# A change to a kernel

A Trainium2 kernel in raw Bass. Each change is traced through the code before it is run; then its result is given, and at the end why.

## The inputs

From the reference program:

~~~python
D_MODEL = 2048
BATCH = 1
SEQ = 256
DEPTH = 2
N_A_LAYERS = DEPTH // 2
N_B_LAYERS = DEPTH - N_A_LAYERS
SSM_WIDTH = D_MODEL // 2
SSM_GROUP = 16
SSM_GROUPS = SSM_WIDTH // SSM_GROUP
SSM_STATE = 64
DT_MIN = 0.001
DT_MAX = 0.1
N_HEADS = 16
HEAD_DIM = 128
N_KV_HEADS = 4
HEADS_PER_KV = N_HEADS // N_KV_HEADS
ATTN_WIDTH = N_HEADS * HEAD_DIM
KV_WIDTH = N_KV_HEADS * HEAD_DIM
N_BRANCH = 3
CMP_BLOCK = 32
CMP_STRIDE = 16
SEL_BLOCK = 64
N_SELECT = 16
WINDOW = 512
Q_BLOCK = 64
B_IN_WIDTH = ATTN_WIDTH * (1 + N_BRANCH) + N_BRANCH * N_HEADS
LN_EPS = 1e-5
DEEPNORM_ALPHA = (2 * DEPTH) ** 0.25
DEEPNORM_BETA = (8 * DEPTH) ** -0.25
MASK_VALUE = -1e30
FORCE_SCORE = 1e6
DEPTH_2 = 1
DIFF_WIDTH = D_MODEL // 2
SB_WIDTH = D_MODEL - DIFF_WIDTH
DIFF_QK_DIM = 64
DIFF_V_DIM = 2 * DIFF_QK_DIM
DIFF_HEADS = DIFF_WIDTH // DIFF_V_DIM
SB_HEAD_DIM = 128
SB_HEADS = SB_WIDTH // SB_HEAD_DIM
D_FF = 4 * D_MODEL
ROPE_THETA = 500000.0
ROPE_FRACTION_DEN = 4
BLOCK_Q = 128
def setup_inputs(seed=0):
    out = dict(first_inputs(seed))
    for name, value in second_inputs(seed + 1).items():
        if name != "x":
            out[name + "_2"] = value
    return out
def setup_inputs(seed=0):
    import zlib
    import numpy as np
    out = dict(_drawn_inputs(seed))
    spreads = {}
    factors = {'a_lam_re': 64.0,
     'a_b_re': 3.596,
     'a_b_im': 3.661,
     'a_c_re': 3.674,
     'a_c_im': 3.496,
     'a_b_glu': 38.178,
     'cmp_pos_k': 61.542,
     'cmp_pos_v': 8.0,
     'lambda_q1_2': 8.0,
     'lambda_k1_2': 8.0}
    for name, (base, spread) in spreads.items():
        noise = np.random.default_rng([zlib.crc32(name.encode()), seed]).standard_normal(out[name].shape)
        drawn = base * np.exp(spread * noise) if base else spread * noise
        out[name] = jnp.asarray(drawn.astype(out[name].dtype))
    for name, factor in factors.items():
        out[name] = (out[name] * factor).astype(out[name].dtype)
    return out
~~~

## The kernel

This version passes the check below. Parts that the changes do not touch are left out, as marked.

~~~python
import math
import numpy as np
import concourse.bass as bass
from concourse import mybir
F32 = mybir.dt.float32
F32R = mybir.dt.float32r
ALU = mybir.AluOpType
ACT = mybir.ActivationFunctionType
AX_X = mybir.AxisListType.X
P = 128
TOK = 256
NT = TOK // P
DM = 2048
KT = DM // P
COLS = 512
# ... lines 16 to 21 left out
PH, NB = 4, TOK // 4
QST = NST // 4
HEADS, KVH, HD = 16, 4, 128
NCMP, CSTRIDE, CBLOCK = 15, 16, 32
# ... lines 26 to 32 left out
PI_A = 6.28125
PI_B = float(np.float32(TWO_PI - PI_A - (TWO_PI - PI_A) % (2.0 ** -20)))
PI_C = float(np.float32(TWO_PI - PI_A - PI_B))
NEG, BIG = -1e30, 3e38
# ... lines 37 to 43 stand in the diff
G_BOUT, G_QKV, G_WOUT, G_MLP = 32, 36, 48, 52
N_UNITS = 82
LAST_ROOT, LAST_TILE = 6, 3
OUT_ORDER = ([(c, k) for c in range(2) for k in range(6)] + [(c, k) for k in (6, 7) for c in range(2)]
# ... lines 48 to 52 left out
ROTARY_AT = [(1, 6), (1, 7), (2, 1), (2, 3), (7, 3), (7, 7), (8, 3), (8, 5)]
PARTNER = [(r + 8) % 16 if r < 16 else r for r in range(32)]
PORTIONS = [(0, 0, 4), (0, 4, 4), (1, 0, 2), (1, 2, 2), (1, 4, 4), (0, 8, 4), (1, 8, 4), (0, 12, 4), (1, 12, 4)]
class Steps:
    def __init__(self, eng, sem):
        self.eng, self.sem, self.base, self.n = eng, sem, 0, 0
    def inc(self, ins):
        ins.then_inc(self.sem, 1)
        self.n += 1
        return self.base + self.n
    def wait(self, value=None):
        self.eng.wait_ge(self.sem, self.base + self.n if value is None else value)
    def link(self, ins):
        self.inc(ins)
        self.wait()
_CONST = {}
_at = 0
for _name, _width in [("ident", P), ("steps", 16), ("causal", 3 * P), ("strict", P), ("later", P), ("ones", P),
                      ("cos", TOK), ("sin", TOK), ("cmp_bias", NT * 16), ("cmp_valid", NT * 16)]:
# ... lines 72 to 78 left out
        at, width = _CONST[name]
        c[:, at:at + width] = value.reshape(P, width)
    row, col = np.arange(P)[:, None], np.arange(P)[None, :]
# ... lines 82 to 103 left out
def build(nc, ins, out):
# ... lines 105 to 110 left out
    def sem(name):
        return ctx.enter_context(nc.semaphore(name))
    K1 = 1024
    RAW = at("raw", [P, SLOTS, 2, COLS], F32, base)
# ... lines 115 to 118 left out
    X = at("x_rows", [P, NT, DM], F32, base + 96 * K1)
# ... lines 120 to 132 left out
    END = 207 * K1 + 500
# ... lines 134 to 136 left out
    PT = small("param_cols", [P, 2, P])
    TMP = small("transposed_tmp", [P, 2, 2, TOK])
    def const(name):
        a, w = _CONST[name]
        return CST[:, a:a + w]
    ID = const("ident")
# ... lines 143 to 149 left out
    TINY = small("tiny", [P, 2])
    MS = small("mean_squares", [P, 8])
    HNC = small("head_gains", [P, 2])
    ssm = region(157 * K1, END)
    UT = ssm("u_cols", [P, CB, PH, NB])
    YT = ssm("y_cols", [P, CB, TOK])
# ... lines 156 to 160 left out
    KD = ssm("tap_blocks", [P, 2, 3, P])
# ... lines 162 to 167 left out
    UP = [at(f"u_phases{i}", [P, QST, NB], F32, placed["y_cols"] + (4 + 2 * i) * K1) for i in range(2)]
# ... lines 169 to 174 left out
    core = region(112 * K1, 144 * K1)
    BT = core("b_rows", [P, QST, 2, P])
    BU = core("block_inputs", [P, 2, QST, NB])
    T1 = core("products_a", [P, 2, QST * NB])
    T2 = core("products_b", [P, 2, QST * NB])
# ... lines 180 to 190 stand in the diff
    KVS = comp("kv_sums", [P, 10, COLS])
    KVC = at("kv_cmp", [P, 2, 2, CSTRIDE, TOK // CSTRIDE, 2, KVH], F32R, base + 112 * K1)
    GB = comp("gain_bias_half", [P, 2, DM // 2])
    HS = comp("cmp_rows", [P, 2, P])
    HC = comp("cmp_hidden", [P, 2, 16, KVH])
    W2 = comp("cmp_w2", [P, 2, HD])
    nsa = region(kv_end, END)
    OB = nsa("branch_out", [P, 3, NT, COLS])
    ZB = nsa("z_tmp", [P, NT, COLS])
# ... lines 200 to 212 stand in the diff
           at("gate_w_low", [P, KT, GATES], F32R, base + kv_end + 6 * K1)]
    HN = at("normed_rows", [P, NT, DM], F32, base + 173 * K1)
    GB2 = at("gain_bias", [P, 2, DM], F32, base + 181 * K1)
    SQR = at("row_squares_out", [P, COLS], F32, base + 203 * K1)
    att = region(157 * K1, END)
    DQ = att("diff_q_cols", [P, 4, TOK])
    DK = att("diff_k_halves", [P, 2, 4, TOK])
    DV = att("diff_v_rows", [P, NT, COLS])
    SQ = att("sb_q_cols", [P, 4, TOK])
    SK = att("sb_k_cols", [P, 4, TOK])
    SV = att("sb_v_rows", [P, NT, COLS])
# ... lines 224 to 230 left out
    SM = att("head_small", [P, 2, 24])
    RR = att("root_columns", [P, TOK])
    KR = att("diff_k_cols", [P, 4, TOK])
# ... lines 234 to 240 left out
    ACC = [ctx.enter_context(nc.psum_tensor(f"acc{i}", [P, NT, COLS], F32)) for i in range(2)]
    BANKS = [ctx.enter_context(nc.psum_tensor(f"banks{i}", [P, 2, COLS], F32)) for i in range(2)]
    BK = [BANKS[i // 2][:, i % 2, :] for i in range(4)]
# ... lines 244 to 249 left out
    act_part = sem("act_part")
# ... lines 251 to 277 left out
    comp_full, comp_act, comp_dve = sem("comp_full"), sem("comp_act"), sem("comp_dve")
    gate_split, gate_full, gate_tanh = sem("gate_split"), sem("gate_full"), sem("gate_tanh")
    gw_in = sem("gw_in")
    s_full, nm_ready, p_ready = sem("s_full"), sem("nm_ready"), sem("p_ready")
    t_full, pt_ready, o_full, o_read = sem("t_full"), sem("pt_ready"), sem("o_full"), sem("o_read")
# ... lines 283 to 306 left out
    C_FILL, Q_FILL = 0, 2
# ... lines 308 to 321 left out
    def _(sp):
        def slot(unit, s, src, view=None):
# ... lines 324 to 327 left out
            dst = RAW[:, s, :, :] if view is None else view
            sp.dma_start(dst, src).then_inc(raw_in[s], 16)
        def unit_wide(unit, w, col0, row0=0):
# ... lines 331 to 350 left out
        def u_phases(q):
# ... lines 352 to 356 left out
            for k in range(PH):
                for s4 in range(4):
                    dst = UP[q % 2].rearrange("p (b s) n -> p b s n", b=2)[32 * k:32 * k + 32, :, s4, :]
                    sp.dma_start(dst, UT[32 * s4:32 * s4 + 32, 2 * q:2 * q + 2, PH - 1 - k, :]).then_inc(u_in[q - 1], 16)
# ... lines 361 to 374 left out
        for u, c in enumerate(KV_COL):
# ... lines 376 to 378 left out
            for s in range(SLOTS):
                w1 = ins["cmp_w1_k" if s < 4 else "cmp_w1_v"]
                src = w1[bass.ds(1024 * (s % 4), 1024), :].rearrange("(i d) e -> d i e", d=HD)
# ... lines 382 to 407 left out
    def _(pe):
        def tick(tau, s, mode, pair, kt, start, stop, xh, xl):
            k = s % SPLIT
            pe.wait_ge(lo_ready, tau + 1)
            for j in range(2):
                first, last = start and j == 0, stop and j == 1
                for n, (xa, wa) in enumerate(((xh, WH), (xh, WL), (xl, WH))):
# ... lines 415 to 418 left out
                    else:
                        for m in range(4):
                            ins_ = nc.tensor.matmul(ACC[pair][:, m // 2, (m % 2) * TOK:(m % 2 + 1) * TOK],
                                                    wa[:, k, j, m * P:(m + 1) * P], xa[:, kt + j, :],
                                                    start=first and n == 0 and m % 2 == 0, stop=last and n == 2,
                                                    skip_group_check=True)
            ins_.then_inc(slot_used, 1)
        def gemm(unit, group, mode, xh=XH, xl=XL, ready=None, extras=None, s0=0, s1=SLOTS, kt0=0, parity=None):
# ... lines 427 to 450 left out
        def tile_turn(first, n, rows=0):
# ... lines 452 to 468 left out
        def transposes(first, rows, ready=None, i0=0, i1=8):
# ... lines 470 to 484 left out
        def whole_tick(s):
            pe.wait_ge(raw_in[s], 16)
            pe.wait_ge(tr_tmp, TR_X + s + 1)
            for j in range(2):
                kt = 2 * s + j
                for m in range(4):
                    ins_ = nc.tensor.matmul(ACC[0][:, m // 2, (m % 2) * TOK:(m % 2 + 1) * TOK], RAW[:, s, j, m * P:(m + 1) * P],
                                            XF[kt // 8][:, kt % 8, :], start=kt == 0 and m % 2 == 0, stop=kt == KT - 1,
                                            skip_group_check=True)
# ... lines 494 to 506 left out
        def c_turn(n):
            bank = ring(C_FILL + n)
# ... lines 509 to 519 left out
        def b_turn(q):
            pe.wait_ge(bb_spread, q + 1)
            for n in range(4):
                bank = ring(b_fill(q, n))
# ... lines 524 to 527 left out
        def u_turn():
            bank = ring(u_fill())
# ... lines 530 to 536 left out
        def bu(q):
# ... lines 538 to 542 left out
            for ri in range(2):
                bank = ring(bu_fill(q, ri))
# ... lines 545 to 548 left out
        def taps(q):
            pe.wait_ge(cx_first, q + 1)
            pe.wait_ge(cx_spread, q + 1)
            bank = ring(tap_fill(q))
# ... lines 553 to 660 left out
        pe.wait_ge(comp_dve, 2)
        for kv_ in range(2):
            for s4 in range(4):
                s = 4 * kv_ + s4
                pe.wait_ge(lo_ready, (U_KV + 3) * SLOTS + s + 1)
# ... lines 666 to 696 left out
        pe.wait_ge(comp_dve, 3)
# ... lines 698 to 705 left out
        nc.tensor.transpose(BK[2][:, P:P + 32], PR[0:32, 1, :], ID[0:32, 0:32])
        for t in range(NT):
            ins_ = nc.tensor.transpose(BK[2][:, t * GATES:(t + 1) * GATES], GT[0:GATES, t * P:(t + 1) * P], ID[0:GATES, 0:GATES])
        ins_.then_inc(gate_full, 1)
        def rows_turn(g):
            pe.wait_ge(rows_ready, g + 1)
            for i in range(2):
                for j in range(2):
                    for t in range(NT):
                        h = 2 * i + j
                        ins_ = nc.tensor.transpose(BK[i][:, (j * NT + t) * P:(j * NT + t + 1) * P],
                                                   YB[:, t, h * P:(h + 1) * P], ID)
                ins_.then_inc(tr_full, 1)
        def group(g, more):
            def scores(n):
                if n == 0:
                    pe.wait_ge(acc_free, g * 4 + (G_NSA + 1))
                if n < 2:
# ... lines 724 to 749 stand in the diff
                ins_.then_inc(t_full, 1)
            def values(n):
# ... lines 752 to 763 stand in the diff
                ins_.then_inc(o_full, 1)
            for j in range(3):
                def attend(s, j=j):
                    i = 8 * j + s
                    if 2 <= i < 12:
# ... lines 769 to 775 stand in the diff
                gemm(g * 4 + (U_NSA + 4), g * 4 + (G_NSA + 4), "cols", parity=0)
            if more:
                rows_turn(g)
        for g in range(4):
            group(g, g < 3)
# ... lines 781 to 793 left out
        def root_columns():
            pe.wait_ge(root_diag, 1)
            for t_ in range(NT):
                ins_ = nc.tensor.matmul(BK[3][:, t_ * P:(t_ + 1) * P], const("ones"), RD[:, t_, :], start=True, stop=True)
            ins_.then_inc(root_cols, 1)
        def diff_scores(n):
# ... lines 800 to 808 left out
            for m in range(2):
                for t in range(NT):
                    lo, w = (0, P) if t == 0 else (P, TOK)
# ... lines 812 to 833 left out
        def head_turn(order, turned):
            pe.wait_ge(on_dve, order + 1)
            bank = BK[3] if order % 8 < 4 else BK[2]
# ... lines 837 to 851 left out
        def sb_sums(n):
# ... lines 853 to 857 left out
            nc.tensor.matmul(BK[1][:, P:TOK], const("ones"), c[:, TOK:384], start=False, stop=True,
                             skip_group_check=True).then_inc(sb_summed, 1)
# ... lines 860 to 918 left out
        def wide(unit, free, pairs, ready=None, extras=None):
# ... lines 920 to 956 left out
    def _(act):
# ... lines 958 to 968 left out
        def unit(base_=0, first=None, extras=None, ticks=SLOTS):
            for s in range(ticks):
                high(base_)
                if s == 0 and first is not None:
                    first()
                if extras is not None:
                    extras(s)
# ... lines 976 to 986 left out
        for dst, src in rows:
# ... lines 988 to 1007 left out
        def c_copy(n):
            bank = filled(C_FILL + n)
# ... lines 1010 to 1041 left out
        def b_copy(q):
            for n in range(4):
                bank = filled(b_fill(q, n))
# ... lines 1045 to 1047 left out
        def u_turned():
            bank = filled(u_fill())
            nc.scalar.activation(UP[0][:, :, :].rearrange("p s n -> p (s n)"), bank[:, :], ACT.Copy).then_inc(ring_read, 1)
        def bu_copy(q):
            if q:
                act.wait_ge(inputs_read, q)
            for ri in range(2):
                bank = filled(bu_fill(q, ri))
                nc.scalar.activation(BU[:, ri, :, :].rearrange("p s n -> p (s n)"), bank[:, :], ACT.Copy).then_inc(ring_read, 1)
        def taps_copy(q):
            bank = filled(tap_fill(q))
# ... lines 1059 to 1062 left out
            for s4 in range(4):
                h = slice(32 * s4, 32 * s4 + 32)
                dst = KD.rearrange("p b d c -> p (b d) c")[h, :, 32 * s4:32 * s4 + 32]
# ... lines 1066 to 1073 left out
        def decay(q):
            if q >= 2:
                act.wait_ge(scanned, q - 1)
            nc.scalar.activation(DECAY[:, q % 2, :, 1:NB], SP[:, 6, 8 * q:8 * q + 8].unsqueeze(2).to_broadcast([P, QST, NB - 1]),
                                 ACT.Copy).then_inc(decay_ready, 1)
# ... lines 1079 to 1086 left out
        def z_epilogue(zu):
            for b in range(2):
                if b == 0:
                    done(SLOTS * (zu + 3))
                nc.scalar.activation(ZT[:, 4 * zu + 2 * b:4 * zu + 2 * b + 2, :].rearrange("p m t -> p (m t)"),
                                     ACC[zu][:, b, :], ACT.Tanh, scale=0.5).then_inc(act_part, 1)
# ... lines 1093 to 1095 left out
        def beside(tau):
            if tau == 0:
                params_copy(1, 1)
                act.wait_ge(params_done, 1)
                nc.scalar.activation(SP[:, 0, :], PT[:, 1, 64:96], ACT.Exp).then_inc(tab_act, 1)
# ... lines 1101 to 1103 left out
            if tau == 1:
                act.wait_ge(tab_dve, 1)
                nc.scalar.activation(SP[:, 1, :], SP[:, 3, :], ACT.Exp)
                nc.scalar.activation(SP[:, 6, :], SP[:, 3, :], ACT.Exp, scale=float(PH)).then_inc(tab_act, 1)
            if tau == 2:
                act.wait_ge(tab_dve, 2)
                nc.scalar.activation(SP[:, 4:6, :], SP[:, 4:6, :], ACT.Sin, scale=SINK).then_inc(tab_act, 1)
# ... lines 1111 to 1124 left out
            if tau == 5:
                act.wait_ge(tab_dve, 3)
                nc.scalar.activation(BASE[:, :, :, :], BASE[:, :, :, :], ACT.Sin, scale=SINK).then_inc(tab_act, 1)
# ... lines 1128 to 1195 left out
        for c in range(2):
# ... lines 1197 to 1199 left out
            for m in range(4):
                bias = PT[:, 0, 72 + 4 * c + m:73 + 4 * c + m]
                if c == 0 and m == 0:
                    act.wait_ge(glu_bias, 1)
                nc.scalar.activation(ACC[c][:, m // 2, (m % 2) * TOK:(m % 2 + 1) * TOK], ACC[c][:, m // 2, (m % 2) * TOK:(m % 2 + 1) * TOK],
                                     ACT.Tanh, scale=0.5, bias=bias).then_inc(act_part, 1)
# ... lines 1206 to 1208 left out
        def tile_turned(first, m, row, gain, bias):
# ... lines 1210 to 1213 left out
            for kt in range(k0, k0 + width):
                j = kt - k0
                ins_ = nc.scalar.activation(TMP[:, m % 2, :, :].rearrange("p j t -> p (j t)")[:, j * P:(j + 1) * P],
                                            BK[k0 // 4][:, kt % 4 * P:(kt % 4 + 1) * P], ACT.Identity,
                                            scale=PT[:, row, gain + kt:gain + kt + 1], bias=PT[:, row, bias + kt:bias + kt + 1])
            ins_.then_inc(tr_tmp, 1)
        for m in range(9):
            tile_turned(TR_X1, m, 0, 0, 16)
            if m in (4, 6, 7):
# ... lines 1223 to 1229 stand in the diff
            for k in range(4):
                b, half = divmod(k, 2)
                if k < 3:
                    act.wait_ge(kv_added, 3 * n + k + 1)
                else:
                    act.wait_ge(acc_free, G_KV + n + 1)
                nc.scalar.activation(KVC[:, n, half, :, :, 0, 2 * b:2 * b + 2].rearrange("p i n h -> p h n i"),
                                     KVS[:, 4 * n + k, :].rearrange("p (h n i) -> p h n i", h=2, i=CSTRIDE), ACT.Copy).then_inc(kv_high, 1)
# ... lines 1238 to 1244 stand in the diff
                nc.scalar.activation(KVS[0:8 * NCMP, 8 + kv_, 0:2 * P], BK[kv_][0:8 * NCMP, 0:2 * P], ACT.Copy).then_inc(comp_act, 1)
        def comp_hidden(s):
            if s != 2:
                return
            act.wait_ge(comp_turned, 1)
            for i in range(2):
                nc.scalar.activation(HC[:, i, 0:NCMP, :].rearrange("p n h -> p (n h)"), BK[2][:, 64 * i:64 * i + NCMP * KVH],
                                     ACT.Gelu_apprx_tanh).then_inc(comp_act, 1)
        unit(first=comp_rows, extras=comp_hidden)
        unit(first=lambda: half_copy(U_KV + 4, G_KV + 3, VS[:, 0, :]))
        unit(first=lambda: half_copy(U_KV + 5, G_KV + 4, flat(KW[:, 0:2, :])))
        unit(first=lambda: half_copy(U_KV + 6, G_KV + 5, VW[:, 0, :]))
        act.wait_ge(gate_full, 1)
        nc.scalar.activation(GT[0:GATES, :], BK[3][0:GATES, 0:TOK], ACT.Tanh, scale=0.5).then_inc(gate_tanh, 1)
        def rows_copy(g):
            for i in range(2):
                m = g * 2 + (TR_Y + i)
                act.wait_ge(tr_full, m + 1)
                act.wait_ge(split_done, m - 1)
                nc.scalar.activation(TMP[:, i, :, :], BK[i].rearrange("p (j t) -> p j t", j=2)[:, :, :], ACT.Copy).then_inc(tr_tmp, 1)
        def group(g, more, base_):
            def probs(n):
# ... lines 1267 to 1286 stand in the diff
                act.wait_ge(slot_used, g * 32 + SLOTS * (U_NSA + 2 + j))
                if j:
                    act.wait_ge(z_used, g * 3 + j)
                for t in range(NT):
                    nc.scalar.activation(ZB[:, t, :], ACC[(1 + j) % 2][:, t, :], ACT.Tanh, scale=0.5).then_inc(z_tanh, 1)
# ... lines 1292 to 1307 left out
        def q_epilogue(g):
            act.wait_ge(slot_used, g * 32 + SLOTS * (U_NSA + 5))
            nc.scalar.activation(flat(QT[:, 0:2, :]), ACC[0][:, 0, :], ACT.Copy, scale=HD ** -0.5).then_inc(act_part, 1)
        done(SLOTS * (U_NSA + 1))
        nc.scalar.activation(flat(QT[:, 0:2, :]), ACC[0][:, 0, :], ACT.Copy, scale=HD ** -0.5).then_inc(act_part, 1)
# ... lines 1313 to 1332 left out
        def lambda_powers():
            act.wait_ge(lam_dve, 1)
            nc.scalar.activation(LSM[:, 0:2], LSM[:, 0:2], ACT.Exp).then_inc(lam_act, 1)
        def raw_epilogue(n):
            unit_ = U_QKV + [0, 1, 6, 7][n]
            dst = (DQ, KR)[n % 2]
# ... lines 1339 to 1341 left out
            for b in range(2):
                nc.scalar.activation(flat(dst[:, 2 * b:2 * b + 2, :]), ACC[n % 2][:, b, :], ACT.Copy,
                                     scale=64 ** -0.5 if n % 2 == 0 else 1.0).then_inc(rot_raw, 1)
        def qkv_epilogue(n):
# ... lines 1346 to 1351 left out
            dst = {2: DV[:, 0, :], 5: SV[:, 0, :]}[kind]
# ... lines 1353 to 1363 left out
        def head_copy(kind, order):
            act.wait_ge(tr_full, TR_MIX + order + 1)
            act.wait_ge(split_done, TR_MIX + order - 1)
            nc.scalar.activation(TMP[:, order % 2, 0, :], BK[2 if kind else 3][:, 0:TOK], ACT.Identity, bias=0.0,
                                 scale=HNC[:, kind:kind + 1]).then_inc(tr_tmp, 1)
        def second_stage(kind, j, i):
            for h in range(4):
                n = 4 * j + h
                order = 8 * j + (0 if kind == "diff" else 4) + h
                if kind == "diff":
                    if i == 4 * h:
                        for m in range(2):
                            dst = (P1, P2)[m]
# ... lines 1377 to 1379 left out
                            for t in range(NT):
                                lo, w = (0, P) if t == 0 else (P, TOK)
                                ins_ = nc.scalar.activation(dst[:, n % 2, lo:lo + w], BK[m][:, lo:lo + w], ACT.Exp,
                                                            bias=SM[:, n % 2, 2 * m + t:2 * m + t + 1], scale=-1.0,
                                                            accum_out=SM[:, n % 2, 4 + 2 * m + t:5 + 2 * m + t])
                            ins_.then_inc(a_act, 1)
                    if i == 4 * h + 2:
# ... lines 1387 to 1389 left out
                        nc.scalar.activation(PT2[:, n % 2, :], BK[2][:, 0:384], ACT.Copy).then_inc(b_act, 1)
# ... lines 1391 to 1394 left out
                else:
                    if i == 4 * h:
                        act.wait_ge(sb_abs, n + 1)
                        a = SA[:, n % 2, :]
                        nc.scalar.activation(a, a, ACT.Exp).then_inc(sb_act, 1)
                        act.wait_ge(sb_act, 3 * n + 1)
                        nc.scalar.activation(a, a, ACT.Ln, bias=1.0).then_inc(sb_act, 1)
                    if i == 4 * h + 4:
                        act.wait_ge(f_dve, 2 * n + 2)
                        nc.scalar.activation(SA[:, n % 2, :], SB[:, n % 2, :], ACT.Exp).then_inc(sb_act, 1)
# ... lines 1405 to 1426 left out
        def gained(chunk):
            for i in (2 * chunk, 2 * chunk + 1):
                act.wait_ge(tr_full, TR_H2 + i + 1)
                for j in range(2):
                    kt = 2 * i + j
                    ins_ = nc.scalar.activation(XH[:, kt, :], BK[i % 4][:, j * TOK:(j + 1) * TOK], ACT.Copy,
                                                scale=PT[:, 0, 48 + kt:49 + kt])
# ... lines 1434 to 1487 left out
    def _(v):
        steps = Steps(v, dve_steps)
        seen = [SLOTS]
        V = nc.vector
# ... lines 1492 to 1499 left out
        def unit(base_=0, first=None, extras=None, ticks=SLOTS):
            for s in range(ticks):
                low(base_)
                if s == 0 and first is not None:
                    first()
                if extras is not None:
                    extras(s)
        def flat(x):
            return x.rearrange("p m t -> p (m t)")
        def negated(scores, t, smallest):
            mask = const("causal")[:, 0:P] if t == 0 else const("causal")[:, P:3 * P]
            return V.tensor_tensor_reduce(scores, scores, mask, -1.0, BIG, ALU.add, ALU.min, accum_out=smallest)
# ... lines 1512 to 1517 left out
        def split(high, low_, src, sem_=None):
# ... lines 1519 to 1527 left out
        def split_turned(first, i0=0, i1=8):
# ... lines 1529 to 1646 left out
        both = [P, 2, QST * NB]
# ... lines 1648 to 1708 left out
        def beside(tau):
# ... lines 1710 to 1761 left out
            if tau == 13:
                v.wait_ge(params_done, 2)
                V.tensor_scalar(PT[:, 0, 72:80], PT[:, 0, 72:80], 0.5, None, ALU.mult, ALU.bypass).then_inc(glu_bias, 1)
# ... lines 1765 to 1781 left out
        steps.wait()
        for c in range(2):
            for b in range(2):
# ... lines 1785 to 1798 left out
                src = YT[:, 4 * c + 2 * b:4 * c + 2 * b + 2, :].rearrange("p k (i n) -> p k i n", i=PH)
# ... lines 1800 to 1815 left out
        def chunk_stats(chunk, group):
            v.wait_ge(acc_free, group + 1)
            for t in range(NT):
                steps.inc(V.bn_stats(STATS[:, t, chunk, :], X[:, t, chunk * COLS:(chunk + 1) * COLS]))
        def tile_residual(t, chunk, group, alpha):
            xr = X[:, t, chunk * COLS:(chunk + 1) * COLS]
            ins_ = V.scalar_tensor_tensor(xr, xr, alpha, ACC[group % 2][:, t, :], ALU.mult, ALU.add)
            if t:
                ins_.then_inc(acc_free, 1)
                v.wait_ge(acc_free, group + 1)
# ... lines 1826 to 1829 left out
            V.tensor_scalar(MS[:, t:t + 1], MV[:, t, 1:2], LN_EPS, None, ALU.add, ALU.bypass).then_inc(ms_rows, 1)
        def tile_normed(t, c):
            xr = X[:, t, c * COLS:(c + 1) * COLS]
            V.tensor_scalar(xr, xr, MV[:, t, 0:1], RSTD[:, t:t + 1], ALU.subtract, ALU.mult).then_inc(tile_rows, 1)
# ... lines 1834 to 1844 left out
        def layer_norm(order, group, unit_, first):
            v.wait_ge(tile_full, order + 1)
            tile_residual(0, 3, group, ALPHA)
# ... lines 1848 to 1852 left out
            tile_residual(1, 3, group, ALPHA)
# ... lines 1854 to 1867 left out
                low(0)
            tile_split(first, 8)
        layer_norm(0, G_AOUT + 3, U_KV, TR_X1)
# ... lines 1871 to 1877 stand in the diff
        def kvc_add(n):
            pos = (PT[:, 0, 80:112], PT[:, 1, 96:128])[n]
            v.wait_ge(slot_used, SLOTS * (U_KV + n + 1))
            for k in range(4):
                b, half = divmod(k, 2)
                shift = pos[:, CSTRIDE * half:CSTRIDE * (half + 1)].unsqueeze(1).unsqueeze(1).to_broadcast([P, 2, TOK // CSTRIDE, CSTRIDE])
                V.tensor_tensor(kv_pieces(KVS[:, 4 * n + k, :]), kv_pieces(ACC[(G_KV + n) % 2][:, b, :]), shift,
                                ALU.add).then_inc(kv_added if k < 3 else acc_free, 1)
        def kvc_low(n, k):
            b, half = divmod(k, 2)
# ... lines 1888 to 1890 left out
            else:
                v.wait_ge(acc_free, G_KV + n + 1)
            hi_, lo_ = (KVC[:, n, half, :, :, part_, 2 * b:2 * b + 2].rearrange("p i n h -> p h n i") for part_ in range(2))
            ins_ = V.tensor_tensor(lo_, kv_pieces(KVS[:, 4 * n + k, :]), f32(hi_), ALU.subtract)
            if k == 3:
                ins_.then_inc(comp_dve, 1)
            else:
                steps.inc(ins_)
        def kvc_lows(n):
            return lambda s: kvc_low(n, s - 1) if 1 <= s <= 4 else None
# ... lines 1901 to 1922 stand in the diff
            if i:
                ins_.then_inc(ln_cols, 1)
            else:
                steps.inc(ins_)
        steps.link(V.tensor_scalar(GATE[:, :, :].rearrange("p t n -> p (t n)"), BK[2][:, 0:NT * GATES], 1.0, 0.25, ALU.add, ALU.mult))
        for t in range(NT):
            steps.inc(V.tensor_scalar(GATE[:, t, 0:HEADS], GATE[:, t, 0:HEADS], const("cmp_valid")[:, 16 * t:16 * t + 1],
                                      None, ALU.mult, ALU.bypass))
        steps.wait()
        def rows_split(g):
            for i in range(2):
                v.wait_ge(tr_tmp, g * 2 + (TR_Y + i + 1))
                kt = slice(g * 4 + 2 * i, g * 4 + 2 * i + 2) if isinstance(g, int) else bass.ds(g * 4 + 2 * i, 2)
# ... lines 1936 to 1982 stand in the diff
                    ins_ = V.scalar_tensor_tensor(z_, z_, 1.0, ACC[(1 + j) % 2][:, t, :], ALU.add, ALU.mult)
                    if t:
                        ins_.then_inc(acc_free, 1)
# ... lines 1986 to 1995 left out
                if j == 2:
                    v.wait_ge(z_used, g * 3 + 3)
                    V.tensor_copy(TINY[:, 0:1], TINY[:, 1:2]).then_inc(rows_ready, 1)
# ... lines 1999 to 2016 left out
        def q_epilogue(g, share):
            v.wait_ge(act_part, share)
            v.wait_ge(slot_used, g * 32 + SLOTS * (U_NSA + 5))
            V.tensor_scalar(flat(QT[:, 2:4, :]), ACC[0][:, 1, :], HD ** -0.5, None, ALU.mult, ALU.bypass).then_inc(acc_free, 1)
# ... lines 2021 to 2024 left out
        n0, per = steps.n, GROUP_STEPS
# ... lines 2026 to 2063 left out
        def rotary_tables():
# ... lines 2065 to 2068 left out
            steps.wait()
        def lambda_sums():
            v.wait_ge(lam_in, 64)
            steps.link(V.tensor_tensor(LAM4[:, 0:4:2, :], LAM4[:, 0:4:2, :], LAM4[:, 1:4:2, :], ALU.mult))
            V.tensor_reduce(LSM[:, 0:2], LAM4[:, 0:4:2, :], AX_X, ALU.add).then_inc(lam_dve, 1)
# ... lines 2074 to 2079 left out
        def rotary(n, b):
            d = (DQ, KR)[n % 2][:, 2 * b:2 * b + 2, :]
            wide = [P, 2, TOK]
            v.wait_ge(rot_raw, 2 * n + b + 1)
            steps.link(V.stream_shuffle(flat(RT[:, :, :]), flat(d), PARTNER))
            steps.inc(V.tensor_tensor(RT[:, :, :], RT[:, :, :], const("sin").unsqueeze(1).to_broadcast(wide), ALU.mult))
            steps.link(V.tensor_tensor(d, d, const("cos").unsqueeze(1).to_broadcast(wide), ALU.mult))
            if n % 2:
                for m in range(2):
                    half = slice(64 * m, 64 * m + 64)
                    ins_ = V.tensor_tensor(DK[half, m, 2 * b:2 * b + 2, :], d[half, :, :], RT[half, :, :], ALU.add)
                    if m == 0:
                        steps.inc(ins_)
            else:
                ins_ = V.tensor_tensor(d, d, RT[:, :, :], ALU.add)
            ins_.then_inc(rot_done, 1)
            v.wait_ge(rot_done, 2 * n + b + 1)
        def raw_copied(n):
            v.wait_ge(rot_raw, 2 * n + 2)
            V.tensor_copy(TINY[:, 0:1], TINY[:, 1:2]).then_inc(acc_free, 1)
        def qkv_epilogue(n):
# ... lines 2101 to 2109 left out
            for b in range(2):
                dst = (SQ if kind == 3 else SK)[:, 2 * b:2 * b + 2, :]
# ... lines 2112 to 2136 left out
        def second_stage(kind, j, i):
            for h in range(4):
# ... lines 2139 to 2141 left out
                if kind == "diff":
                    if i == 4 * h:
                        for m in range(2):
                            v.wait_ge(a_full, 2 * n + m + 1)
                            for t in range(NT):
                                lo, w = (0, P) if t == 0 else (P, TOK)
# ... lines 2148 to 2155 left out
                        for t in range(NT):
                            lo, w = (0, P) if t == 0 else (P, TOK)
# ... lines 2158 to 2170 left out
                else:
                    if j and i == 4 * h + 8:
                        mean_square(order)
                    if i == 4 * h:
# ... lines 2175 to 2178 left out
                        V.scalar_tensor_tensor(a, b, 2.0, s_, ALU.mult, ALU.subtract).then_inc(sb_abs, 1)
                        if j and h >= 2:
                            normed(order - 2)
                    if i == 4 * h + 1:
# ... lines 2183 to 2186 left out
                        V.tensor_tensor(diagonal(c), diagonal(c), const("strict").unsqueeze(1).to_broadcast([P, 2, P]),
# ... lines 2188 to 2198 left out
        for n in range(12):
            j, kind = divmod(n, 6)
            def beside(s, n=n, j=j, kind=kind):
# ... lines 2202 to 2209 left out
                        rotary_tables()
                if n == 2 and s == 0:
                    lambda_sums()
                if n == 2 and s == 4:
# ... lines 2214 to 2225 stand in the diff
            if n == 0:
                qkv_epilogue(11)
            for i in (2 * n, 2 * n + 1):
                second_stage("sb", 1, i)
        def gained_left(chunk):
            for i in (2 * chunk, 2 * chunk + 1):
                v.wait_ge(tr_tmp, TR_H2 + i + 1)
                for j in range(2):
                    kt = 2 * i + j
                    ins_ = V.scalar_tensor_tensor(XL[:, kt, :], BK[i % 4][:, j * TOK:(j + 1) * TOK], PT[:, 0, 48 + kt:49 + kt],
                                                  f32(XH[:, kt, :]), ALU.mult, ALU.subtract)
# ... lines 2237 to 2248 left out
        def inverse_mean_squares():
            v.wait_ge(row_squares, 12)
            steps.link(V.tensor_reduce(MS[:, NT:2 * NT], CS[:, :, :], AX_X, ALU.add))
# ... lines 2252 to 2258 left out
        def hidden(q, j):
# ... lines 2260 to 2268 left out
            for b in range(2):
                if b:
                    v.wait_ge(acc_free, q * 8 + (G_MLP + j + 1))
                else:
                    steps.wait()
# ... lines 2274 to 2277 left out
            for b in range(2):
                kt = 4 * j + 2 * b
                v.wait_ge(hid_high, q * 8 + (2 * j + b + 1))
                V.tensor_tensor(flat(HL[:, kt:kt + 2, :]), HID[:, b, :], f32(flat(HH[:, kt:kt + 2, :])), ALU.subtract).then_inc(h_ready, 1)
# ... lines 2282 to 2295 left out
        n0, per = steps.n - QUARTER_STEPS, QUARTER_STEPS
# ... lines 2297 to 2330 left out
    def _(pool):
        GP = nc.gpsimd
        steps = Steps(pool, pool_steps)
        GP.memset(PR[:, 0, :], 0.0).then_inc(pool_steps, 1)
        pool.wait_ge(pool_steps, 1)
        tiles = lambda w: w.rearrange("(k p) -> k p", p=P)
# ... lines 2337 to 2341 left out
        for dst, src in rows:
            pool.dma_start(dst, src).then_inc(params_in, 16)
# ... lines 2344 to 2354 left out
        def gains(dst, name, layer, cols):
            src = ins[name][layer] if layer is not None else ins[name]
# ... lines 2357 to 2361 left out
        for half in range(2):
# ... lines 2363 to 2374 left out
            for n in range(4):
                t, part_ = n % 2, slice(n // 2 * COLS, (n // 2 + 1) * COLS)
                xr = X[:, t, half * DM // 2 + n // 2 * COLS:half * DM // 2 + (n // 2 + 1) * COLS]
                pool.wait_ge(slot_used, U_KV * SLOTS + 3 + 16 * half + 4 * n)
                steps.link(GP.tensor_tensor(xr, xr, GB[:, 0, part_], ALU.mult))
                pool.wait_ge(slot_used, U_KV * SLOTS + 5 + 16 * half + 4 * n)
# ... lines 2381 to 2387 left out
        pool.wait_ge(comp_dve, 3)
        pool.dma_start(GW[:, :, :], B_IN[:, ZW * 4:ZW * 4 + GATES].rearrange("(k p) n -> p k n", p=P)).then_inc(gw_in, 16)
        pool.wait_ge(tr_full, TR_Y + 8)
        pool.wait_ge(o_read, 40)
# ... lines 2392 to 2449 left out
~~~

## The check

Each version is built for the chip and then run in the instruction-level simulator with its race detector on. The run must end, and the outputs must be finite and agree with the reference within bounds. A version can fail by a data race, a semaphore race, a deadlock, NaN or inf, wrong values, a read of memory that it has not written, or a refusal by the build. The simulator fills memory that was never written with NaN and refuses most reads of bytes that still belong to an earlier tile. The race detector takes semaphore waits and drains, with what follows from them, as order. Queue order serves between TensorE's matmuls and transposes, except in the row-tile case below; on another engine it does not order a compute instruction's write after an earlier compute instruction's read, whatever the distance. It also counts as data races, when nothing orders them, two engines on one PSUM bank and 32-partition quadrant, reads included; two matmuls from different row tiles of one tiling mode into one bank and quadrant; and two Pool instructions in which different Q7 cores both read or both write the same 16 partitions, the cores being counted from each operand's start partition. A wait on an engine's compute instruction covers its earlier compute instructions. Most reads of SBUF or PSUM bytes last written under another tensor's name are refused, padding included.

## Change 1, to the kernel above

~~~diff
--- before.py
+++ after.py
@@ -37,7 +37,7 @@
 LN_EPS, NORM_EPS = 1e-5, 1e-6
 LAM_INIT = 0.8 - 0.6 * math.exp(-0.3 * 0)
 PARAM_DMAS = 7
-GROUP_STEPS, QUARTER_STEPS = 63, 8
+GROUP_STEPS, QUARTER_STEPS = 61, 8
 U_AIN, U_GLU, U_AOUT, U_KV, U_NSA = 0, 4, 5, 7, 14
 U_BOUT, U_QKV, U_WOUT, U_MLP = 30, 34, 46, 50
 G_AIN, G_GLU, G_AOUT, G_KV, G_NSA = 0, 4, 6, 10, 16
@@ -180,11 +180,11 @@
     BB = core("b_powers", [P, 2, QST, PH, 2, 16])
     CC = core("c_compact", [P, 2, NST, 16])
     kv = region(157 * K1, END)
-    KS = kv("k_slc_cols", [P, KVH, TOK])
+    KCS = kv("k_cmp_slc_cols", [P, KVH, 16 + TOK])
+    KC, KS = KCS[:, :, 0:16], KCS[:, :, 16:]
     KW = kv("k_win_cols", [P, KVH, TOK])
     VS = kv("v_slc_rows", [P, NT, COLS])
     VW = kv("v_win_rows", [P, NT, COLS])
-    KC = kv("k_cmp_cols", [P, 16, KVH])
     VC = kv("v_cmp_rows", [P, KVH, HD])
     kv_end = (157 + 16) * K1 + 256 + 2048
     comp = region(kv_end, END)
@@ -200,13 +200,13 @@
     QT = nsa("q_cols", [P, 4, TOK])
     PB_ = nsa("probs", [P, 2, 384])
     PTB = nsa("probs_cols", [P, 2, 384])
-    CP = nsa("cmp_probs", [P, 2, 4, 16])
+    CP = nsa("cmp_probs", [P, 2, 4, 32])
     GATE = nsa("gates", [P, NT, GATES])
     NM = nsa("neg_max", [P, 2, 8])
     RS = nsa("row_sum", [P, 2, 8])
     OS = nsa("out_scale", [P, 2, 8])
     YB = OB[:, 0, :, :]
-    PTC = nsa("cmp_probs_cols", [P, 2, COLS])
+    PTC = nsa("cmp_probs_cols", [P, 2, P])
     GT = at("gate_cols", [P, TOK], F32, placed["probs"])
     GW = at("gate_w", [P, KT, GATES], F32, base + kv_end)
     GWS = [at("gate_w_high", [P, KT, GATES], F32R, base + kv_end + 3 * K1),
@@ -724,26 +724,19 @@
                     pe.wait_ge(tr_tmp, g * 2 + (TR_Y - 1 + n))
                 if n >= 2:
                     pe.wait_ge(p_ready, g * 10 + (n - 1))
-                bank = BK[n % 2]
-                if n < 2:
-                    for h in range(4):
-                        ins_ = nc.tensor.matmul(bank[:, h * 16:(h + 1) * 16], QT[:, h, n * P:(n + 1) * P],
-                                                KC[:, :, g:g + 1].rearrange("p n o -> p (n o)"), start=True, stop=True)
-                else:
-                    h, keys = (n - 2) % 4, KS if n < 6 else KW
-                    for t in range(NT):
-                        lo, w = (0, P) if t == 0 else (P, TOK)
-                        ins_ = nc.tensor.matmul(bank[:, lo:lo + w], QT[:, h, t * P:(t + 1) * P],
-                                                keys[:, g:g + 1, 0:w].rearrange("p o k -> p (o k)"),
-                                                start=t == 0, stop=t == NT - 1, skip_group_check=True)
+                h, keys, more_ = (n, KCS, 16) if n < 4 else (n - 6, KW, 0)
+                for t in range(NT):
+                    lo, w = (0, P + more_) if t == 0 else (P + more_, TOK + more_)
+                    ins_ = nc.tensor.matmul(BK[n % 2][:, lo:lo + w], QT[:, h, t * P:(t + 1) * P],
+                                            keys[:, g:g + 1, 0:w].rearrange("p o k -> p (o k)"),
+                                            start=t == 0, stop=t == NT - 1, skip_group_check=True)
                 ins_.then_inc(s_full, 1)
             def turn(n):
                 pe.wait_ge(p_ready, g * 10 + (n + 1))
                 if n:
                     pe.wait_ge(pt_ready, g * 10 + n)
-                if n < 2:
-                    for h in range(4):
-                        ins_ = nc.tensor.transpose(BK[2][0:16, h * P:(h + 1) * P], CP[:, n, h, :], ID)
+                if n in (4, 5):
+                    ins_ = nc.tensor.transpose(BK[2][:, 0:P], CP[:, n - 4, :, :].rearrange("p h n -> p (h n)"), ID)
                 else:
                     for b in range(3):
                         ins_ = nc.tensor.transpose(BK[2][:, b * P:(b + 1) * P], PB_[:, n % 2, b * P:(b + 1) * P], ID)
@@ -752,12 +745,13 @@
                 pe.wait_ge(pt_ready, g * 10 + (n + 1))
                 if n:
                     pe.wait_ge(o_read, g * 10 + n)
-                if n < 2:
+                if n in (4, 5):
                     for h in range(4):
-                        ins_ = nc.tensor.matmul(BK[3][:, h * P:(h + 1) * P], PTC[:, n % 2, h * P:(h + 1) * P],
-                                                VC[:, g:g + 1, :].rearrange("p o d -> p (o d)"), start=True, stop=True)
+                        own = slice(32 * h, 32 * h + 32)
+                        ins_ = nc.tensor.matmul(BK[3][:, h * P:(h + 1) * P], PTC[own, n - 4, :],
+                                                VC[own, g:g + 1, :].rearrange("p o d -> p (o d)"), start=True, stop=True)
                 else:
-                    v = VS if n < 6 else VW
+                    v = VS if n < 4 else VW
                     for b, (t, k) in enumerate(((0, 0), (1, 0), (1, 1))):
                         ins_ = nc.tensor.matmul(BK[3][:, t * P:(t + 1) * P], PTB[:, n % 2, b * P:(b + 1) * P],
                                                 v[:, k, g * HD:(g + 1) * HD], start=b < 2, stop=b != 1)
@@ -769,7 +763,7 @@
                         values(i - 2)
                     if 1 <= i < 11:
                         turn(i - 1)
-                    if i < 10:
+                    if i < 4 or 6 <= i < 10:
                         scores(i)
                 gemm(g * 4 + (U_NSA + 1 + j), g * 4 + (G_NSA + 1 + j), "rows", extras=attend, parity=1 + j)
             if more:
@@ -1223,7 +1217,10 @@
                 high(0)
         def half_copy(unit_, group, dst, scale=1.0):
             done(SLOTS * (unit_ + 1))
-            nc.scalar.activation(dst, ACC[group % 2][:, 0, :], ACT.Copy, scale=scale).then_inc(act_part, 1)
+            src = ACC[group % 2][:, 0, :]
+            if dst.ndim == 3:
+                src = src.rearrange("p (m t) -> p m t", t=TOK)
+            nc.scalar.activation(dst, src, ACT.Copy, scale=scale).then_inc(act_part, 1)
         def flat(x):
             return x.rearrange("p m t -> p (m t)")
         def kvc_high(n):
@@ -1238,7 +1235,7 @@
         unit(ticks=SLOTS - 3)
         unit(first=lambda: kvc_high(0))
         unit(first=lambda: kvc_high(1))
-        unit(first=lambda: half_copy(U_KV + 2, G_KV + 2, flat(KS[:, 0:2, :])))
+        unit(first=lambda: half_copy(U_KV + 2, G_KV + 2, KS[:, 0:2, :]))
         def comp_rows():
             done(SLOTS * (U_KV + 4))
             for kv_ in range(2):
@@ -1267,20 +1264,22 @@
                 act.wait_ge(nm_ready, g * 10 + (n + 1))
                 if n >= 2:
                     act.wait_ge(t_full, g * 10 + (n - 1))
-                if n < 2:
-                    nc.scalar.activation(CP[:, n, :, :], CP[:, n, :, :], ACT.Exp).then_inc(p_ready, 1)
+                if n in (4, 5):
+                    nc.scalar.activation(CP[:, n - 4, :, 0:16], CP[:, n - 4, :, 0:16], ACT.Exp).then_inc(p_ready, 1)
                     return
+                more_ = 16 if n < 4 else 0
                 for t in range(NT):
                     lo, w = (0, P) if t == 0 else (P, TOK)
-                    ins_ = nc.scalar.activation(PB_[:, n % 2, lo:lo + w], BK[n % 2][:, lo:lo + w], ACT.Exp,
+                    at_ = lo + more_ * (t + 1)
+                    ins_ = nc.scalar.activation(PB_[:, n % 2, lo:lo + w], BK[n % 2][:, at_:at_ + w], ACT.Exp,
                                                 bias=NM[:, n % 2, t:t + 1], scale=-1.0, accum_out=RS[:, n % 2, t:t + 1])
                 ins_.then_inc(p_ready, 1)
             def turned_probs(n):
                 act.wait_ge(t_full, g * 10 + (n + 1))
                 if n >= 2:
                     act.wait_ge(o_full, g * 10 + (n - 1))
-                if n < 2:
-                    nc.scalar.activation(PTC[0:16, n, :], BK[2][0:16, :], ACT.Copy).then_inc(pt_ready, 1)
+                if n in (4, 5):
+                    nc.scalar.activation(PTC[:, n - 4, :], BK[2][:, 0:P], ACT.Copy).then_inc(pt_ready, 1)
                 else:
                     nc.scalar.activation(PTB[:, n % 2, :], BK[2][:, 0:384], ACT.Copy).then_inc(pt_ready, 1)
             def z_tanh_(j):
@@ -1871,7 +1870,10 @@
         def half_copy(unit_, group, dst, scale=1.0):
             part()
             v.wait_ge(slot_used, SLOTS * (unit_ + 1))
-            ins_ = V.tensor_scalar(dst, ACC[group % 2][:, 1, :], scale, None, ALU.mult, ALU.bypass)
+            src = ACC[group % 2][:, 1, :]
+            if dst.ndim == 3:
+                src = src.rearrange("p (m t) -> p m t", t=TOK)
+            ins_ = V.tensor_scalar(dst, src, scale, None, ALU.mult, ALU.bypass)
             ins_.then_inc(acc_free, 1)
         def kv_pieces(x):
             return x.rearrange("p (h n i) -> p h n i", h=2, i=CSTRIDE)
@@ -1901,22 +1903,27 @@
         unit(ticks=SLOTS - 3)
         unit(first=lambda: kvc_add(0), extras=kvc_lows(0))
         unit(first=lambda: kvc_add(1), extras=kvc_lows(1))
-        unit(first=lambda: half_copy(U_KV + 2, G_KV + 2, flat(KS[:, 2:4, :])))
+        unit(first=lambda: half_copy(U_KV + 2, G_KV + 2, KS[:, 2:4, :]))
         unit()
         unit(first=lambda: half_copy(U_KV + 4, G_KV + 3, VS[:, 1, :]))
-        steps.inc(V.memset(KC[:, NCMP:16, :], 0.0))
+        steps.inc(V.memset(KC[:, :, NCMP:16], 0.0))
         steps.inc(V.memset(VC[:, :, :], 0.0))
         steps.wait()
         v.wait_ge(comp_full, 1)
-        steps.inc(V.tensor_copy(KC[:, 0:NCMP, :].rearrange("p n h -> p (n h)"), BK[0][:, 0:NCMP * KVH]))
-        V.tensor_copy(VC[0:NCMP, :, :].rearrange("p h d -> p (h d)"), BK[1][0:NCMP, :]).then_inc(comp_dve, 1)
+        steps.inc(V.tensor_copy(KC[:, :, 0:NCMP], BK[0][:, 0:NCMP * KVH].rearrange("p (n h) -> p h n", h=KVH)))
+        for r in range(4):
+            ins_ = V.tensor_copy(VC[32 * r:32 * r + NCMP, :, :].rearrange("p h d -> p (h d)"), BK[1][0:NCMP, :])
+            if r == 3:
+                ins_.then_inc(comp_dve, 1)
+            else:
+                steps.inc(ins_)
         unit(first=lambda: half_copy(U_KV + 5, G_KV + 4, flat(KW[:, 2:4, :])))
         v.wait_ge(natural_done, 1)
         v.wait_ge(gw_in, 16)
         steps.link(V.tensor_copy(GWS[0][:, :, :], GW[:, :, :]))
         V.tensor_tensor(GWS[1][:, :, :], GW[:, :, :], f32(GWS[0][:, :, :]), ALU.subtract).then_inc(gate_split, 1)
         unit(first=lambda: half_copy(U_KV + 6, G_KV + 5, VW[:, 1, :]))
-        steps.inc(V.memset(PTC[:, :, :], 0.0))
+        steps.inc(V.memset(CP[:, :, :, :], 0.0))
         v.wait_ge(gate_full, 2)
         for i in range(2):
             ins_ = V.tensor_tensor(PT[:, 1, 16 * i:16 * i + 16], BK[2][:, P + 16 * i:P + 16 * i + 16], PT[:, 0, 32:48], ALU.mult)
@@ -1936,47 +1943,53 @@
                 split(HH[:, kt, :], HL[:, kt, :], TMP[:, i, :, :])
         def group(g, more, base_):
             def maxima(n):
-                v.wait_ge(s_full, g * 10 + (n + 1))
-                if n < 2:
-                    c = CP[:, n, :, :]
-                    bias = const("cmp_bias")[:, 16 * n:16 * n + 16].unsqueeze(1).to_broadcast([P, 4, 16])
-                    steps.link(V.tensor_tensor(c, BK[n][:, 0:64].rearrange("p (h n) -> p h n", h=4), bias, ALU.add))
-                    steps.link(V.tensor_reduce(NM[:, n, 0:4], c, AX_X, ALU.max))
-                    V.tensor_tensor(c, c, NM[:, n, 0:4].unsqueeze(2).to_broadcast([P, 4, 16]), ALU.subtract).then_inc(nm_ready, 1)
+                if n in (4, 5):
+                    c = CP[:, n - 4, :, 0:16]
+                    if n == 4:
+                        steps.wait()
+                    steps.link(V.tensor_reduce(NM[:, n % 2, 0:4], c, AX_X, ALU.max))
+                    V.tensor_tensor(c, c, NM[:, n % 2, 0:4].unsqueeze(2).to_broadcast([P, 4, 16]), ALU.subtract).then_inc(nm_ready, 1)
                     return
-                steps.inc(V.tensor_copy(TINY[:, 0:1], TINY[:, 1:2]))
+                v.wait_ge(s_full, g * 8 + ((n if n < 4 else n - 2) + 1))
+                more_ = 16 if n < 4 else 0
+                if more_:
+                    blocks = BK[n % 2][:, 0:2 * (P + 16)].rearrange("p (t k) -> p t k", t=NT)[:, :, 0:16]
+                    steps.inc(V.tensor_tensor(CP[:, :, n, 0:16], blocks, const("cmp_bias").rearrange("p (t k) -> p t k", t=NT), ALU.add))
+                else:
+                    steps.inc(V.tensor_copy(TINY[:, 0:1], TINY[:, 1:2]))
                 for t in range(NT):
                     lo, w = (0, P) if t == 0 else (P, TOK)
-                    ins_ = negated(BK[n % 2][:, lo:lo + w], t, NM[:, n % 2, t:t + 1])
+                    at_ = lo + more_ * (t + 1)
+                    ins_ = negated(BK[n % 2][:, at_:at_ + w], t, NM[:, n % 2, t:t + 1])
                     if t:
                         ins_.then_inc(nm_ready, 1)
                     else:
                         steps.inc(ins_)
             def scales(n):
                 v.wait_ge(p_ready, g * 10 + (n + 1))
-                w = 4 if n < 2 else 2
+                w = 4 if n in (4, 5) else 2
                 rs, os = RS[:, n % 2, 0:w], OS[:, n % 2, 0:w]
-                if n < 2:
-                    steps.link(V.tensor_reduce(rs, CP[:, n, :, :], AX_X, ALU.add))
-                    gate = GATE[:, n, bass.ds(g * 4, 4)]
+                if n in (4, 5):
+                    steps.link(V.tensor_reduce(rs, CP[:, n - 4, :, 0:16], AX_X, ALU.add))
+                    gate = GATE[:, n - 4, bass.ds(g * 4, 4)]
                 else:
-                    branch, h = (1 if n < 6 else 2), (n - 2) % 4
+                    branch, h = (1, n) if n < 4 else (2, n - 6)
                     gate = GATE[:, :, bass.ds(g * 4 + (branch * HEADS + h), 1)].rearrange("p t o -> p (t o)")
                 steps.link(V.reciprocal(rs, rs))
                 steps.inc(V.tensor_tensor(os, rs, gate, ALU.mult))
             def outputs(n):
                 steps.wait()
                 v.wait_ge(o_full, g * 10 + (n + 1))
-                for m in range(4 if n < 2 else 2):
-                    branch, t, h = (0, n, m) if n < 2 else (1 if n < 6 else 2, m, (n - 2) % 4)
+                for m in range(4 if n in (4, 5) else 2):
+                    branch, t, h = (0, n - 4, m) if n in (4, 5) else (1, m, n) if n < 4 else (2, m, n - 6)
                     ins_ = V.tensor_scalar(OB[:, branch, t, h * HD:(h + 1) * HD], BK[3][:, m * P:(m + 1) * P],
                                            OS[:, n % 2, m:m + 1], None, ALU.mult, ALU.bypass)
-                    if m == (3 if n < 2 else 1):
+                    if m == (3 if n in (4, 5) else 1):
                         ins_.then_inc(o_read, 1)
                     else:
                         steps.inc(ins_)
             def z_epilogue(j):
-                v.wait_ge(o_read, g * 10 + (2, 6, 10)[j])
+                v.wait_ge(o_read, g * 10 + (6, 4, 10)[j])
                 for t in range(NT):
                     v.wait_ge(z_tanh, g * 6 + (2 * j + t + 1))
                     z_ = ZB[:, t, :]
@@ -2214,12 +2227,12 @@
                     lambdas()
                 if s == 1 and kind in (1, 2):
                     raw_copied(2 * j + kind - 1)
-                if (n, s) in ROTARY_AT:
-                    rotary(*divmod(ROTARY_AT.index((n, s)), 2))
                 if kind >= 3:
                     second_stage("diff", j, 8 * (kind - 3) + s)
                 elif j:
                     second_stage("sb", j - 1, 8 * kind + s)
+                if (n, s) in ROTARY_AT:
+                    rotary(*divmod(ROTARY_AT.index((n, s)), 2))
             unit(first=(lambda n=n: qkv_epilogue(n - 1)) if n else None, extras=beside, ticks=SLOTS if n else SLOTS - 3)
         for n in range(12):
             low(0)
~~~

### Trace

1. Hunks in order.
- `GROUP_STEPS` goes from 63 to 61.
- `KC` and `KS` become views of one tensor `KCS` [P,4,272]; the old `KC` is removed.
- `CP` widens to [P,2,4,32]; `PTC` shrinks to [P,2,128].
- PE `scores`: heads n=0..3 use `KCS` (widths 144, 272), n=6..9 use `KW`; banks `BK[n % 2]`.
- PE `turn`: n=4,5 do one transpose into `BK[2][:, 0:P]`.
- PE `values`: n=4,5 do four matmuls with operands on partitions `own`, into `BK[3]`.
- PE `attend`: `scores` is skipped for i=4,5, so `s_full` rises by 8 per group.
- ACT and DVE `half_copy`: 3-D destination for `KS`.
- ACT `probs`, `turned_probs`: compressed branch at n=4,5; column offsets `at_`.
- DVE setup: `KC` layout, four copies into `VC`, memset of `CP` instead of `PTC`.
- DVE `maxima`, `scales`, `outputs`, `z_epilogue`: new indices, `s_full` count g*8, `o_read` counts (6,4,10).
- DVE `rotary` moves behind `second_stage`.

2. Space. Per partition, `KCS` is 4·272·4 = 4352 bytes, the old `KS` 4096 plus `KC` 256. The region holds 4352+3·4096+2048 = 18688 bytes, and `kv_end` gives 16·1024+256+2048 = 18688. They match. In `nsa`, `CP` grows from 512 to 1024 bytes and `PTC` falls from 4096 to 1024, so the region shrinks.

3. `GROUP_STEPS`. Only the printed functions changed, so their `steps` increments are compared.
- Old `maxima`: n=0,1 two links each (4); n=2..9 one `TINY` copy and one `negated` each (16); total 20.
- New `maxima`: n=4,5 one link each (2); the other eight 2 each (16); total 18.
- `scales`: 3 each for the compressed pair, 2 each for eight: 22 in both versions.
- `outputs`: 3 each for the pair, 1 each for eight: 14 in both.
The difference is 2, and 63−2 = 61 agrees.

4. Score banks. For n<4, t=0 writes columns 0..144 and t=1 writes 144..416, inside the 512 fp32 of a bank. `start` is set for t=0 only; it clears the bank's written-bits, so t=1 overwrites its disjoint columns. Layout: compressed scores at 0..16, keys at 16..144, compressed at 144..160, keys at 160..416. `at_` gives 0+16 = 16 for t=0 and 128+32 = 160 for t=1. `blocks` views 0..288 as two rows of 144 and takes 0..16 and 144..160. All offsets agree; for n≥6 `more_` is 0 and the old layout stands.

5. `s_full`. Increments per group come from n=0,1,2,3,6,7,8,9. `maxima(0)` waits g*8+1, `maxima(3)` g*8+4, `maxima(6)` g*8+5, `maxima(9)` g*8+8; for g=3 the last wait is 32, the final count. Each wait names its own producer.

6. Is a score bank overwritten while still read? `scores(2)` waits `p_ready` ≥ g*10+1, the end of `probs(0)`, which followed `nm_ready` and so the DVE reads of `BK[0]`, the `blocks` read included. `scores(6)` waits g*10+5, which is `probs(4)` and covers `probs(2)`. `scores(7)` waits g*10+6 and covers `probs(3)`. `p_ready` and `nm_ready` still rise ten times per group, since n=4,5 each increment once. The first scores of a group keep their `tr_tmp` waits.

7. `CP`. The memset zeroes all of it under its own name and is followed by the printed `steps.wait()` after the gate scaling. `maxima(n<4)` writes `CP[:, :, n, 0:16]`. `maxima(4)` does `steps.wait()` before its reduce, which covers all four head writes for both t, so `maxima(5)` is covered as well. Columns 16..32 stay zero. Can the next group's `maxima(0)` overwrite `CP` while `turn(5)` still reads it? `outputs(9)` of the earlier group waits `o_full` ≥ g*10+10, a PE increment later than `turn(5)`; a wait on a compute instruction covers earlier compute instructions of that engine. The ACT exponent on `CP` is covered by the `p_ready` waits in `scales`. The DVE calling loop is left out.

8. `turn(4)` and `PTC`. Input is [128,128], output `BK[2][:, 0:P]`; row 32h+k holds head h, block k. It waits `pt_ready` ≥ g*10+4, the previous read of `BK[2]`. `turned_probs(4)` writes all 128 partitions of `PTC[:, 0, :]` before `values(4)` reads it through `pt_ready` ≥ g*10+5, so the removed memset is not needed. Reuse in the next group is held by the `o_full` wait in `turned_probs`.

9. `KC` and `VC`. The `KC` memset covers column 15, and the copy fills 0..15 from `BK[0]` viewed as (n h). The scores now read these columns through `KCS`, the same tensor name that wrote them. `VC` is zeroed, then rows 0..15, 32..47, 64..79 and 96..111 are copied from `BK[1][0:NCMP]`, disjoint writes starting on quadrant boundaries. The Trainium skill does not say that a VectorE copy may not start its output in another quadrant. The `comp_dve` increment sits on the last copy and covers the earlier three; its count is unchanged.

10. `values(4)`, run by hand.
- h=0: `PTC[0:32, 0, :]`, `VC[0:32, g]`, output `BK[3][:, 0:128]`.
- h=1: operands on partitions 32..64, output columns 128..256.
- h=2: partitions 64..96, columns 256..384.
- h=3: partitions 96..128, columns 384..512.
The Trainium skill, "TensorE: Matmul & The Clock Gate", states that the row tile follows the partition where the two operands start, and that K=32 matmuls on distinct row groups run concurrently. So these are row tiles 0, 32, 64 and 96 of one tiling mode. `BK[3]` is `BANKS[1][:, 1, :]`, 512 fp32, one bank. Each output has 128 partitions and covers all four quadrants of it. Is there an order between h=0 and h=1? The loop holds no wait: `pt_ready` and `o_read` are waited before it, and `ins_.then_inc(o_full, 1)` comes only after h=3. The Trainium skill, "PSUM — Partial Sum Buffer", states that different row tiles may not access one bank at the same time and that disjoint columns still collide. The check withholds queue order across row tiles and counts this pair as a data race. The old code used full 128-row operands, a single row tile. The conflict arises in group 0 at i=6, on every schedule.

11. `z_epilogue`. `OB` branch 0 is now written by `outputs(4)` and `outputs(5)`, done at `o_read` 6; branch 1 by n=0..3, done at 4; branch 2 at 10. The tuple (6,4,10) matches the branches. `outputs(5)` needs `values(5)` at i=7, the last tick of unit j=0. The place where `z_epilogue(0)` is called is left out, so whether DVE has issued `outputs(5)` by then is not decided here. In PE program order `values(4)` at i=6 precedes the end of that unit.

12. `rotary` move. It swaps two DVE calls within one tick. At (7,3), (7,7), (8,3), (8,5) the `sb` stage now runs first; PE's `rot_done` waiter is left out. This stage runs after all four attention groups.

13. Weighing. Space, step counts, offsets, `s_full`, `CP` and `PTC` close on printed lines. The four matmuls of `values(4)` write one bank and the same quadrants from four row tiles with nothing ordering them, which is certain and is met in the first group. Possible trouble in `z_epilogue` or the `rotary` order rests on unseen lines and would come later. The forecast is a data race on `BK[3]`.

Verdict before the run: it fails with a data race (chance of passing: 6 in 100).

### Result

The version failed with a data race.

~~~text
PsumBankConflict: PSUM bank conflict (core 0): PE WRITE(banks1) and the earlier PE WRITE(banks1) both use PSUM bank 7, partitions 0-31, and nothing orders them: the earlier instruction is PE instruction #3043 and engine PE is only synchronized with PE instructions through #3030. PSUM collision: two Tensor Engine matmuls from different row tiles (stationary operands at SBUF partitions 0 and 32, tiling mode 32x128) write the same PSUM bank quadrant (partitions 0-127 and 0-127) without ordering. The PE array runs different row tiles of one tiling mode concurrently; on trn2 this is NRT error 1004 (PSUM_COLLISION) at 4 or more fp32 columns per matmul and silently wrong sums at 1-2 columns.
Prior Instruction I-4981 :  PE Matmult wait:S[o_read]>=4 out=[dt.float32@banks1_set+512:[[1024, 128], [1, 128]]] in=[dt.float32@v_cmp_rows_103_set:[[512, 32], [1, 128]], dt.float32@cmp_probs_cols_120_set:[[256, 32], [1, 128]]] start_tensor_calc=True stop_tensor_calc=True tile_size=(32, 128) tile_position=(0, 0) 
Current Instruction I-4982 :  PE Matmult out=[dt.float32@banks1_set+640:[[1024, 128], [1, 128]]] in=[dt.float32@v_cmp_rows_103_set+16384:[[512, 32], [1, 128]], dt.float32@cmp_probs_cols_120_set+8192:[[256, 32], [1, 128]]] start_tensor_calc=True stop_tensor_calc=True tile_size=(32, 128) tile_position=(32, 0) 
~~~

## Trying a fix

Step 10 found it: instructions #3043, I-4981 and I-4982, are the h=0 and h=1 matmuls of `values(4)`, row tiles 0 and 32 into `BK[3]`, PSUM bank 7. Each tile needs its predecessor's completion; a semaphore wait inside the loop supplies it and keeps the shared transpose.

~~~diff
--- before.py
+++ after.py
@@ -279,4 +279,5 @@
     gate_split, gate_full, gate_tanh = sem("gate_split"), sem("gate_full"), sem("gate_tanh")
     gw_in = sem("gw_in")
+    cmp_tiles = sem("cmp_tiles")
     s_full, nm_ready, p_ready = sem("s_full"), sem("nm_ready"), sem("p_ready")
     t_full, pt_ready, o_full, o_read = sem("t_full"), sem("pt_ready"), sem("o_full"), sem("o_read")
@@ -751,4 +752,7 @@
                         ins_ = nc.tensor.matmul(BK[3][:, h * P:(h + 1) * P], PTC[own, n - 4, :],
                                                 VC[own, g:g + 1, :].rearrange("p o d -> p (o d)"), start=True, stop=True)
+                        if h < 3:
+                            ins_.then_inc(cmp_tiles, 1)
+                            pe.wait_ge(cmp_tiles, g * 6 + (n - 4) * 3 + (h + 1))
                 else:
                     v = VS if n < 4 else VW
~~~

Each of the first three tiles raises `cmp_tiles` and is waited for before the next starts. The count is 3 per call and 6 per group, ending at 24; `o_full` stays on h=3, and `o_read` orders `values(5)` behind `values(4)`. No space changes. The left-out place of `z_epilogue(0)`, the unguarded `NM` write in `maxima(4)` and the moved `rotary` may hide a second fault, so a pass is likely but open. Chance of passing: 70 in 100.

The patched version passed the check.

The run confirms that the three waits on `cmp_tiles` order the four row tiles, and the check reports no second fault behind the first (not run on a chip). The patch cures the fault. It gives up the overlap of the four matmuls, which collide in `BK[3]`, and keeps the shared transpose. The forecast's "unguarded `NM` write" was a guess: the DVE calling loop is left out, and a `p_ready` wait in `scales(2)` may precede that write. The run reported no race there.

## Why change 1 failed

The Trainium skill, "PSUM — Partial Sum Buffer", gives the deciding rule: different row tiles of one tiling mode must not write one bank and quadrant at the same time, so software has to order them. Before the change the compressed branch's value matmuls used full 128-partition operands, one row tile, where queue order serves.

A chip would be harmed: that page reports error 1004 from 4 fp32 columns per matmul, and these have 128 (not run on a chip).

The trace in hindsight. The forecast was right, and step 10 decided it.

Steps 7, 11 and 12 rested in part on left-out lines: the DVE calling loop, the call site of `z_epilogue` and PE's `rot_done` waiter. The failing run stopped before settling steps 11 and 12. The patched version keeps the (6, 4, 10) counts, the moved `rotary` and the `VC` copies of step 9, so none of them fails the check; that settles nothing about the chip.

To carry over. When a change slices matmul operands to blocks of 32 or 64 partitions with different start partitions, check whether their outputs share a PSUM bank and quadrant: if their row and column tile sizes are the same, they are different row tiles of one tiling mode, and TensorE queue order does not separate them, even on disjoint columns. A wait on the earlier matmul's completion, an explicit drain between them, different banks, or operands that keep one row tile cure such writes.
